# A change to a kernel

A Trainium2 kernel in Tile. Each change is traced through the code before it is run; then its result is given, and at the end why.

## The inputs

From the reference program:

~~~python
D_MODEL = 1024
BATCH = 1
SEQ = 512
DEPTH = 1
DEC_BATCH = 8
DEC_SEQ = 1
PAST_LEN = 2048
PAGE_SIZE = 128
SSM_WIDTH = D_MODEL
SSM_GROUP = 16
SSM_GROUPS = SSM_WIDTH // SSM_GROUP
SSM_STATE = 64
SSM_CHUNK = 128
DT_MIN = 0.001
DT_MAX = 0.1
HEAD_DIM = 64
HEADS_PER_GROUP = 4
DIL_WINDOWS = (128, 512, 2048)
DIL_RATES = (1, 4, 16)
N_DIL_GROUPS = 3
ATTN_HEADS = N_DIL_GROUPS * HEADS_PER_GROUP
ATTN_WIDTH = ATTN_HEADS * HEAD_DIM
SLOT_WIDTH = HEADS_PER_GROUP * HEAD_DIM
Q_BLOCK = 128
ALIBI_MAX_EXP = 8.0
D_FF = 2816
RMS_EPS = 1e-6
IN_WIDTH = SSM_WIDTH + 3 * ATTN_WIDTH + 2 * D_MODEL
kernel_name = "hybrid_s5_dilated_attn_macaron_step"
F32 = jnp.float32
~~~

The reference program's inputs, by name, type and shape:

~~~text
x_prompt: float32 [1, 512, 1024]
x_sample: float32 [8, 1, 1024]
state_ssm_re: float32 [1, 8, 64, 64]
state_ssm_im: float32 [1, 8, 64, 64]
cache_kv_w128: float32 [1, 8, 128, 2, 4, 64]
cache_kv_w512: float32 [1, 8, 512, 2, 4, 64]
cache_kv_w2048: float32 [1, 8, 2048, 2, 4, 64]
ffn1_norm: float32 [1, 1024]
ffn1_w_gate: float32 [1, 1024, 2816]
ffn1_w_up: float32 [1, 1024, 2816]
ffn1_w_down: float32 [1, 2816, 1024]
mix_norm: float32 [1, 1024]
w_in: float32 [1, 1024, 5376]
ssm_lambda_re: float32 [1, 64, 64]
ssm_lambda_im: float32 [1, 64, 64]
ssm_b_re: float32 [1, 64, 64, 16]
ssm_b_im: float32 [1, 64, 64, 16]
ssm_c_re: float32 [1, 64, 16, 64]
ssm_c_im: float32 [1, 64, 16, 64]
ssm_d: float32 [1, 1024]
ssm_log_dt: float32 [1, 64]
w_glu: float32 [1, 1024, 1024]
q_gain: float32 [1, 64]
k_gain: float32 [1, 64]
w_proj_a: float32 [1, 1024, 1024]
w_proj_b: float32 [1, 256, 1024]
w_out: float32 [1, 1024, 1024]
ffn2_norm: float32 [1, 1024]
ffn2_w_gate: float32 [1, 1024, 2816]
ffn2_w_up: float32 [1, 1024, 2816]
ffn2_w_down: float32 [1, 2816, 1024]
~~~

## The kernel

This version passes the check below. Parts that the changes do not touch are left out, as marked.

~~~python
import math
from contextlib import ExitStack
import numpy as np
import concourse.bass as bass
import concourse.tile as tile
from concourse import mybir
from concourse.masks import make_identity
F32 = mybir.dt.float32
F32R = mybir.dt.float32r
I32 = mybir.dt.int32
AF = mybir.ActivationFunctionType
ALU = mybir.AluOpType
AX = mybir.AxisListType
PSUM = bass.MemoryType.PSUM
DRAM = bass.MemoryType.DRAM
D = 1024
DFF = 2816
NT = 520
H = 260
QW = 130
KB = 8
FB = 22
PARTS = ((0, 8), (8, 15), (15, 22))
NP = 32
CW = 144
NC = 136
LENS = (128, 512, 2048)
DILS = (1, 4, 16)
EPS = 1e-6
TCARGS = {"schedule_with_timeline_sim": True}
MAGIC = 12582912.0
K1 = 5
EARLY = 2
SC1, SC2 = 2, 3
NG1, NV = 9, 6
WIN_ORDER = (8, 9, *range(8), *range(10, 20), *range(26, 26 + NG1), *range(20, 26), *range(26 + NG1, 42))
WR, WS, AHEAD = 2, 6, 3
def build(tc, A):
    nc = tc.nc
    V, S, G, T = nc.vector, nc.scalar, nc.gpsimd, nc.tensor
    dma = nc.sync.dma_start
    put = nc.scalar.dma_start
    later = nc.gpsimd.dma_start
    ctx = ExitStack()
    def pool(stack, name, bufs=1, space=None):
        kw = {} if space is None else {"space": space}
        return stack.enter_context(tc.tile_pool(name=name, bufs=bufs, **kw))
    cp = pool(ctx, "cp")
    wp = pool(ctx, "wp")
    xp = pool(ctx, "xp")
    tp = pool(ctx, "tp")
    dp = pool(ctx, "dp", space=DRAM)
    s1p = pool(ctx, "s1p", bufs=2, space=PSUM)
    uD = dp.tile([KB, 128, 4, CW], F32, name="uD")
    xD = dp.tile([KB, 128, NT], F32, name="xD")
    gD = dp.tile([16, 128, NT], F32, name="gD")
    pD = dp.tile([128, NP, 2, 64], F32, name="pD")
    qD = dp.tile([128, NP, 3, 64], F32, name="qD")
    kD = dp.tile([16, 64, 112], F32, name="kD")
    yD = dp.tile([NP, 2, 16, 4, NC], F32, name="yD")
    tokD = dp.tile([3, 8, 768], F32, name="tokD")
    snD = dp.tile([8, 12], F32, name="snD")
    pnD = dp.tile([32, 3], F32, name="pnD")
    state = {"big": None, "copy": None}
    def col(name, shape, ap):
        t = cp.tile(shape, F32, name=name)
        dma(t, ap)
        return t
    def cache_moves():
        for g in (2, 1, 0):
            n = (LENS[g] - 1) * 512
            for b in range(8):
                src = A[f"kv{g}"][b].rearrange("w f -> (w f)")[512:]
                dst = A[f"okv{g}"][b].rearrange("w f -> (w f)")[0:n]
                rows = 512 if g == 2 else 128
                w = n // rows
                src = src.rearrange("(a w) -> a w", w=w)
                dst = dst.rearrange("(a w) -> a w", w=w)
                for a in range(0, rows, 128):
                    yield dst[a:a + 128], src[a:a + 128]
    copies = cache_moves()
    def move_rows(t):
        mv = next(copies, None)
        if mv is not None:
            pace = tp.tile([1, 2], F32, name="pace", tag="pace", bufs=2)
            ins = G.tensor_copy(pace[0:1, 0:1], t[0:1, 0:1])
            with tc.issue_after(ins.ins):
                G.dma_start(mv[0], mv[1])
# ... lines 89 to 106 left out
    class Ring:
        def __init__(self, tiles):
            self.tiles, self.i = tiles, 0
        def next(self):
            t = self.tiles[self.i % len(self.tiles)]
            self.i += 1
            return t
    stream, ahead = units(), []
    raws = Ring([wp.tile([128, 1024], F32, name=f"wr{i}") for i in range(WR)])
    whs = Ring([wp.tile([128, 512], F32R, name=f"wh{i}") for i in range(WS)])
    wls = Ring([wp.tile([128, 512], F32R, name=f"wl{i}") for i in range(WS)])
    def wfetch():
        ap = next(stream, None)
        if ap is None:
            return
        n = ap.shape[1]
        raw = raws.next()
        dma(raw[:, 0:n], ap)
        out = []
        for c in range(0, n, 512):
            w = min(512, n - c)
            h = whs.next()
            l = wls.next()
            S.activation(h[:, 0:w], raw[:, c:c + w], AF.Copy)
            V.tensor_tensor(l[:, 0:w], raw[:, c:c + w], h[:, 0:w], ALU.subtract)
            out.append((h, l))
        ahead.append(out)
    def wnext():
        while len(ahead) < AHEAD:
            n = len(ahead)
            wfetch()
            if len(ahead) == n:
                break
        return ahead.pop(0)
    def bigs(stack, name, n):
        p = pool(stack, name, space=PSUM)
        return Ring([p.tile([128, 2, 512], F32, name=f"{name}{i}") for i in range(n)])
    def big():
        return state["big"].next()
    def mark(i):
        tc.stamp_issue_order_token(i.ins, "products")
    def mm(ps, w, xs, k0=0, k1=None):
        n = len(xs)
        for k in range(k0, n if k1 is None else k1):
            xh, xl = xs[k]
            wh, wl = w[k // 4]
            c = slice(k % 4 * 128, (k % 4 + 1) * 128)
            for j, (a, b) in enumerate(((wh, xh), (wh, xl), (wl, xh))):
                for hf in range(2):
                    i = T.matmul(ps[:, hf, 0:H], lhsT=a[:, c], rhs=b[:, hf * H:(hf + 1) * H],
                                 start=k == 0 and j == 0, stop=k == n - 1 and j == 2)
                    mark(i)
    def two(t):
        return t.rearrange("p (a b) -> p a b", a=2)
    def pv(ps):
        return ps[:, :, 0:H]
    def tmp(tag, bufs=2):
        return tp.tile([128, NT], F32, name="t_" + tag, tag=tag, bufs=bufs)
    def rsqrt(y, v, t, q):
        V.tensor_scalar(t.bitcast(I32), v.bitcast(I32), 1, None, op0=ALU.logical_shift_right)
        V.tensor_scalar(y.bitcast(I32), t.bitcast(I32), -1.0, float(0x5F3759DF), op0=ALU.mult, op1=ALU.add)
        V.tensor_scalar(v, v, -0.5, None, op0=ALU.mult)
        for _ in range(3):
            V.tensor_tensor(q, y, y, ALU.mult)
            V.tensor_tensor(q, q, v, ALU.mult)
            V.scalar_tensor_tensor(y, q, 1.5, y, op0=ALU.add, op1=ALU.mult)
    class Norm:
        def __init__(self, wi):
            self.wi = wi
            self.xs = []
            self.sq = []
        def add(self, x, squares=True):
            m = len(self.xs)
            w = wn[:, self.wi * KB + m:self.wi * KB + m + 1]
            xh = xp.tile([128, NT], F32R, name="xh", tag="xh", bufs=KB)
            xl = xp.tile([128, NT], F32R, name="xl", tag="xl", bufs=KB)
            S.activation(xh, x, AF.Copy, scale=w)
            V.scalar_tensor_tensor(xl, x, w, xh, op0=ALU.mult, op1=ALU.subtract)
            self.xs.append((xh, xl))
            if squares:
                self.add_square(x)
        def add_square(self, x):
            if not self.sq:
                self.acc = tp.tile([128, NT], F32, name="acc", tag="acc", bufs=1)
                S.activation(self.acc, x, AF.Square)
            else:
                sq = tmp("sq")
                S.activation(sq, x, AF.Square)
                V.tensor_tensor(self.acc, self.acc, sq, ALU.add)
            self.sq.append(x)
        def finish(self, mark=lambda i: None):
            self.Q = tp.tile([128, QW], F32, name="Rq", tag="Rq", bufs=1)
            ps = s1p.tile([128, 512], F32, name="s1")
            for q in range(4):
                mark(T.matmul(ps[q * 32:q * 32 + 32, 0:QW], lhsT=ones[:, 0:32], rhs=self.acc[:, q * QW:(q + 1) * QW], start=True, stop=True))
            v, t, x = (tmp(n)[:, 0:QW] for n in "GST")
            V.tensor_scalar(v, ps[:, 0:QW], 1.0 / D, EPS, op0=ALU.mult, op1=ALU.add)
            rsqrt(self.Q, v, t, x)
            R = tp.tile([128, NT], F32, name="R", tag="R", bufs=1)
            for hf in range(2):
                ps = s1p.tile([128, 512], F32, name="s1")
                for q in range(2):
                    r = hf * 64 + q * 32
                    T.matmul(ps[:, q * QW:(q + 1) * QW], lhsT=ident[:, r:r + 1].broadcast_to([128, 128]), rhs=self.Q, start=True, stop=True)
                S.activation(R[:, hf * H:(hf + 1) * H], ps[:, 0:H], AF.Copy)
            return R
    def split(pool_, th, tl, src, bufs, scale=None):
        h = pool_.tile([128, NT], F32R, name=th, tag=th, bufs=bufs)
        l = pool_.tile([128, NT], F32R, name=tl, tag=tl, bufs=bufs)
        if scale is None:
            S.activation(h, src, AF.Copy)
            V.tensor_tensor(l, src, h, ALU.subtract)
        else:
            S.activation(h, src, AF.Copy, scale=scale)
            V.scalar_tensor_tensor(l, src, scale, h, op0=ALU.mult, op1=ALU.subtract)
        return h, l
    def ffn(pf, xs, R, X, last_x, filler, first=()):
        first = list(first)
        def product(tag, early):
            if first:
                ps = first.pop(0)
            else:
                ps = big()
                mm(ps, wnext(), xs)
            t = tmp(tag)
            if early:
                S.activation(two(t), pv(ps), AF.Copy)
                V.tensor_tensor(t, t, R, ALU.mult)
            else:
                V.tensor_tensor(two(t), pv(ps), two(R), ALU.mult)
            return t
        for pi, (m0, m1) in enumerate(PARTS):
            a = []
            for m in range(m0, m1):
# ... lines 241 to 245 left out
                a.append(split(pf, "ah", "al", u, 8))
                for _ in range(2 if m == m0 else 1):
                    move_rows(a[-1][0].bitcast(F32))
                if pi or m:
                    filler()
            for m in range(KB):
                pd = big()
                mm(pd, wnext(), a)
                V.scalar_tensor_tensor(two(X[m]), pv(pd), 0.5, two(X[m]), op0=ALU.mult, op1=ALU.add)
# ... lines 255 to 258 left out
    ffn1 = ExitStack()
    state["big"] = bigs(ffn1, "bigA", 3)
    pf = pool(ffn1, "pf")
    sb = pool(ffn1, "sb")
    wn = col("wn", [128, 3 * KB], A["norms"])
    X = [pf.tile([128, NT], F32, name="x", tag="x", bufs=KB) for m in range(KB)]
    wfetch()
    for m in range(KB):
        dma(X[m], A["xT"][m])
        if m in (1, 3):
            wfetch()
    ones = cp.tile([128, 128], F32, name="ones")
    V.memset(ones, 1.0)
    ident = cp.tile([128, 128], F32, name="ident")
# ... lines 273 to 279 left out
        for ps, w in zip(first, w2):
# ... lines 281 to 287 left out
    def ssm_build():
        t32 = lambda name: sb.tile([128, NP], F32, name=name)
# ... lines 290 to 292 left out
        for g2 in range(2):
            src = A["log_dt"]
            dma(ldt[g2 * 64:(g2 + 1) * 64], bass.AP(tensor=src.tensor, offset=src.offset + g2 * NP, ap=[[0, 64], [1, NP]]))
        bre, bim, cre, cim = (sb.tile([128, NP, 16], F32, name=n) for n in ("bre", "bim", "cre", "cim"))
        for t, n in ((bre, "b_re"), (bim, "b_im"), (cre, "c_re"), (cim, "c_im")):
            dma(t, A[n].rearrange("p (a b) -> p a b", b=16))
        zer = sb.tile([16, 48], F32, name="zer")
        G.memset(zer, 0.0)
        later(kD[:, :, 0:48], zer.unsqueeze(1).broadcast_to([16, 64, 48]))
        dg = sb.tile([16, 64, 16], F32, name="dg")
        dsk = sb.tile([16, 64], F32, name="dsk")
# ... lines 304 to 307 left out
        def exp(out, x):
            V.tensor_scalar(a, x, -87.0, 88.0, op0=ALU.max, op1=ALU.min)
            V.tensor_scalar(b, a, 1.4426950408889634, MAGIC, op0=ALU.mult, op1=ALU.add)
            V.tensor_scalar(b, b, -MAGIC, None, op0=ALU.add)
            V.scalar_tensor_tensor(a, b, -0.693359375, a, op0=ALU.mult, op1=ALU.add)
            V.scalar_tensor_tensor(a, b, 2.12194440054690583e-4, a, op0=ALU.mult, op1=ALU.add)
            V.tensor_scalar(c, a, 1.0 / 5040, None, op0=ALU.mult)
            for n in (720, 120, 24, 6, 2, 1):
                V.scalar_tensor_tensor(c, c, 1.0 / n, a, op0=ALU.add, op1=ALU.mult)
            V.tensor_scalar(e.bitcast(I32), b, 8388608.0, 127 * 8388608.0, op0=ALU.mult, op1=ALU.add)
            V.scalar_tensor_tensor(out, c, 1.0, e, op0=ALU.add, op1=ALU.mult)
# ... lines 319 to 339 left out
        for n in (11, 9, 7, 5, 3):
            s = -1.0 if (n // 2) % 2 else 1.0
            V.scalar_tensor_tensor(c, c, s / fac(n), a, op0=ALU.add, op1=ALU.mult)
        V.scalar_tensor_tensor(c, c, 1.0, th, op0=ALU.add, op1=ALU.mult)
        yield
        V.tensor_scalar(e, a, -1.0 / fac(14), None, op0=ALU.mult)
        for n in (12, 10, 8, 6, 4, 2):
            s = -1.0 if (n // 2) % 2 else 1.0
            V.scalar_tensor_tensor(e, e, s / fac(n), a, op0=ALU.add, op1=ALU.mult)
        wq = [sb.tile([128, NP, 5], F32, name=n) for n in ("wqr", "wqi")]
# ... lines 350 to 370 left out
        def cmul(orr, oi, ar, ai, br, bi, t1, t2):
            V.tensor_tensor(t1, ar, br, ALU.mult)
            V.tensor_tensor(t2, ai, bi, ALU.mult)
            V.tensor_tensor(orr, t1, t2, ALU.subtract)
            V.tensor_tensor(t1, ar, bi, ALU.mult)
            V.tensor_tensor(t2, ai, br, ALU.mult)
            V.tensor_tensor(oi, t1, t2, ALU.add)
# ... lines 378 to 381 left out
        for W in (W4, W32):
# ... lines 383 to 385 left out
            V.tensor_copy(W[1][:, 1], xi)
            if W is W4:
                for sq in (t32("w8r"), t32("w8i")), (t32("w16r"), t32("w16i")), (t32("w32r"), t32("w32i")):
                    cmul(*sq, xr, xi, xr, xi, a, b)
# ... lines 390 to 393 left out
        brr, bri = (sb.tile([128, NP, 16], F32, name=n) for n in ("brr", "bri"))
        t1 = sb.tile([128, 640], F32, name="st1")
        t2 = sb.tile([128, 640], F32, name="st2")
        v3 = lambda t: t[:, 0:512].rearrange("p (a b) -> p a b", b=16)
        bc = lambda t: t.unsqueeze(2).broadcast_to([128, NP, 16])
        cmul(brr, bri, bc(fr), bc(fi), bre, bim, v3(t1), v3(t2))
        yield
        pb = [sb.tile([128, 8, 2, 4, 16], F32, name=n) for n in ("pbr", "pbi")]
        qb = [sb.tile([128, 8, 2, 5, 16], F32, name=n) for n in ("qbr", "qbi")]
        for t in pb + qb:
            G.memset(t, 0.0)
        for qt in range(4):
# ... lines 406 to 408 left out
            def wrev(t):
                w = t[:, pr, 0:4]
                r = bass.AP(tensor=w.tensor, offset=w.offset + 3, ap=[list(w.ap[0]), list(w.ap[1]), [-1, 4], [0, 16]])
                return r
            bb = lambda t: t[:, pr].unsqueeze(2).broadcast_to([128, 8, 4, 16])
            for o, (x0, x1), op in ((pb[0], (brr, bri), ALU.subtract), (pb[1], (bri, brr), ALU.add)):
                V.tensor_tensor(t1v, wrev(wq[0]), bb(x0), ALU.mult)
                V.tensor_tensor(t2v, wrev(wq[1]), bb(x1), ALU.mult)
                for g2 in range(2):
                    r = slice(g2 * 64, g2 * 64 + 64)
                    V.tensor_tensor(o[r, :, g2], t1v[r], t2v[r], op)
                yield
            for ri in range(2):
                for hf in range(2):
                    ps = s1p.tile([128, 512], F32, name="s1")
# ... lines 424 to 426 left out
                    st = sb.tile([128, 512], F32, name="pst", bufs=2)
                    S.activation(st, ps, AF.Copy)
                    for g2 in range(2):
                        r = slice(g2 * 64, g2 * 64 + 64)
                        put(pD[r, qt * 8 + hf * 4:qt * 8 + hf * 4 + 4, ri], st[r].rearrange("p (a b) -> p a b", b=128)[:, :, r])
                yield
# ... lines 433 to 436 left out
            for o, (x0, x1), op in ((qb[0], (cre, cim), ALU.subtract), (qb[1], (cim, cre), ALU.add)):
                V.tensor_tensor(t1v, wb(wq[0]), cb(x0), ALU.mult)
                V.tensor_tensor(t2v, wb(wq[1]), cb(x1), ALU.mult)
                if op == ALU.add:
                    V.tensor_scalar(t1[:, 0:640], t1[:, 0:640], -1.0, None, op0=ALU.mult)
                    op = ALU.subtract
                for g2 in range(2):
                    r = slice(g2 * 64, g2 * 64 + 64)
                    V.tensor_tensor(o[r, :, g2], t1v[r], t2v[r], op)
                yield
            for ri in range(2):
                for g2 in range(2):
                    r = slice(g2 * 64, g2 * 64 + 64)
                    dma(qD[r, pr, ri], qb[ri][r, :, g2].rearrange("p a s c -> p a (s c)")[:, :, 16:80])
            for u in range(2):
                ps = s1p.tile([128, 512], F32, name="s1")
# ... lines 453 to 457 left out
                ks = sb.tile([16, 512], F32, name="ks", bufs=2)
                S.activation(ks, ps[0:16], AF.Copy)
                g0 = (qt * 8 + u * 4) * 2
                k0 = ks.rearrange("p (a b) -> p a b", b=64)[:, :, 0:16]
                V.tensor_tensor(k0, k0, dg[:, g0:g0 + 8], ALU.add)
                dma(kD[:, g0:g0 + 8, 48:112], ks.rearrange("p (a b) -> p a b", b=64))
            yield
        kv_ = kD.rearrange("c (a h) f -> c a h f", h=2)
        for g2 in range(2):
            for s in range(4):
                r0 = g2 * 64 + s * 16
                later(qD[r0:r0 + 16, :, 2], kv_[:, :, g2, (3 - s) * 16:(3 - s) * 16 + 64])
        yield
    W4, W32 = ([cp.tile([128, 2, NP], F32, name=f"{n}{i}") for i in range(2)] for n in ("W4", "W32"))
    A1 = cp.tile([128, 2, NP], F32, name="A1")
    building = ssm_build()
    def fill1():
        next(building, None)
    hold = {}
    def last1(m, x):
        if m == 0:
            hold["n"] = Norm(1)
        dma(xD[m], x)
        hold["n"].add(x)
    ffn(pf, n1.xs, R1, X, last1, fill1, first)
    for _ in building:
        pass
    ffn1.close()
    mid = ExitStack()
    bigB = ExitStack()
    state["big"] = bigs(bigB, "bigB", 2)
    sp = pool(bigB, "sp", bufs=1, space=PSUM)
    qkp = pool(mid, "qkp")
# ... lines 491 to 493 left out
    sel = atp.tile([128, 46], F32, name="sel")
    dma(sel, A["sel"])
    ss = sp.tile([128, 2, 512], F32, name="S2", tag="S2")
    qk = []
    def qk_block(b):
        ps = big()
        mm(ps, wnext(), n2.xs)
        t = qkp.tile([128, NT], F32, name="qk", tag="qk", bufs=12)
        S.activation(two(t), pv(ps), AF.Copy)
        qk.append(t)
        sq = tmp("sq")
        S.activation(sq, t, AF.Square)
        for q in range(4):
            T.matmul(ss[q * 32:q * 32 + 24, 0, 0:QW], lhsT=sel[:, 22 - 2 * b:46 - 2 * b], rhs=sq[:, q * QW:(q + 1) * QW],
                     start=b == 0, stop=b == 11)
    qk_block(0)
    qk_block(1)
    ssm = ExitStack()
    smp = pool(ssm, "smp")
    XS = smp.tile([128, 2, NP, 145], F32, name="XS")
    for ri, n in enumerate(("x0_re", "x0_im")):
        dma(XS[:, ri, :, 0:8], A[n].rearrange("p (a b) -> p a b", b=8))
    V.memset(XS[:, :, :, 8:9], 0.0)
    def uload(u):
        t = smp.tile([128, 4, CW], F32, name="ut", tag="ut", bufs=2)
        later(t, uD[u])
        return t
    mts = Ring([smp.tile([128, 12, 128], F32, name=f"mt{i}") for i in range(3)])
    for t in mts.tiles:
        G.memset(t[0:64, :, 64:128], 0.0)
        G.memset(t[64:128, :, 0:64], 0.0)
    def mload(ap, u, q):
        n = ap.shape[2]
        t = mts.next()
        for g2 in range(2):
            r = slice(g2 * 64, g2 * 64 + 64)
            q(t[r, 0:4 * n, r], ap[r, u * 4:u * 4 + 4].rearrange("p a n c -> p (a n) c"))
        return t
    def bank():
        return s1p.tile([128, 512], F32, name="s1")[:, 0:3 * NC].rearrange("p (a b) -> p a b", b=NC)
    def entry():
        for u in range(NP // 4):
            ut, mp = uload(u), mload(pD, u, dma)
            for a in range(4):
                if a % 2 == 0:
                    ps = big()
                for ri in range(2):
                    mark(T.matmul(ps[:, ri, a % 2 * NC:(a % 2 + 1) * NC], lhsT=mp[:, a * 2 + ri], rhs=ut[:, a, 8:CW], start=True, stop=True))
                if a % 2 == 1:
                    p = u * 4 + a - 1
                    src = ps[:, :, 0:2 * NC].rearrange("p r (a b) -> p r a b", b=NC)
                    S.activation(XS[:, 0, p:p + 2, 9:145], src[:, 0], AF.Copy)
                    V.tensor_copy(XS[:, 1, p:p + 2, 9:145], src[:, 1])
            yield
    entering = entry()
    us = Ring([atp.tile([128, 768], F32, name="us", tag="p", bufs=2)[:, 0:4 * CW].rearrange("p (s t) -> p s t", t=CW) for _ in range(2)])
    for t in us.tiles:
        G.memset(t, 0.0)
    for m in range(KB):
        ps = big()
        mm(ps, wnext(), n2.xs)
        u = us.next()
        for hf, c0, c1 in ((0, 0, 256), (0, 256, 260), (1, 260, 384), (1, 384, 512)):
            o = u[:, c0 // 128:(c1 + 127) // 128, 8 + c0 % 128:8 + (c1 - 1) % 128 + 1]
            src = ps[:, hf, c0 - hf * H:c1 - hf * H]
            r = R2[:, c0:c1]
            if c1 - c0 > 128:
                src, r = (x.rearrange("p (a b) -> p a b", b=128) for x in (src, r))
            else:
                o = o[:, 0]
            V.tensor_tensor(o, src, r, ALU.mult)
        for o in (u[:, 0, 0:8], u[:, 3, NC:CW]):
            V.tensor_tensor(o, ps[:, 1, 512 - H:520 - H], R2[:, 512:520], ALU.mult)
        for s in range(4):
            o = uD[m]
            dma(bass.AP(tensor=o.tensor, offset=o.offset + s * 16 * 4 * CW, ap=[[64 * 4 * CW, 2], [CW, 64], [1, CW]]), u[:, s])
        if m > 1:
            next(entering)
    def scan(p0):
        np_ = NP // 2
        pr = slice(p0, p0 + np_)
        sums = smp.tile([128, 2, np_, 16], F32, name="sums", tag="sums", bufs=1)
        def swap(x):
            return bass.AP(tensor=x.tensor, offset=x.offset + x.ap[1][0],
                           ap=[list(x.ap[0]), [-x.ap[1][0], 2]] + [list(d) for d in x.ap[2:]])
        def advance(out, W, x, add):
            n = 1 if len(x.shape) == 3 else x.shape[3]
            t1, t2 = (tmp(t)[:, 0:2 * np_ * n] for t in "ST")
            w = [c[:, :, pr] for c in W]
            if n == 1:
                t1, t2 = (t.rearrange("p (r a) -> p r a", r=2) for t in (t1, t2))
            else:
                w = [c.unsqueeze(3).broadcast_to([128, 2, np_, n]) for c in w]
                t1, t2 = (t.rearrange("p (r a b) -> p r a b", r=2, b=n) for t in (t1, t2))
            V.tensor_tensor(t1, w[0], x, ALU.mult)
            V.tensor_tensor(t2, w[1], swap(x), ALU.mult)
            V.tensor_tensor(t1, t1, t2, ALU.add)
            V.tensor_tensor(out, add, t1, ALU.add)
        def at(j):
            return XS[:, :, pr, 8 + j:8 + j + 121:8]
        for j in range(1, 8):
            advance(sums, W4, sums if j > 1 else at(1), at(1 + j))
            yield
        for b in range(16):
            advance(XS[:, :, pr, 16 + 8 * b], W32, XS[:, :, pr, 8 + 8 * b], sums[:, :, :, b])
            if b % 4 == 3:
                yield
        for j in range(7):
            advance(at(j + 1), W4, at(j), at(j + 1))
            yield
        x0 = [XS[:, ri, pr, 0:8] for ri in range(2)]
        xn = [XS[:, ri, pr, 137:145] for ri in range(2)]
        t = tmp("S")[:, 0:8 * np_].rearrange("p (a b) -> p a b", b=8)
        ab = lambda ri: A1[:, ri, pr].unsqueeze(2).broadcast_to([128, np_, 8])
        for o, a, b, op in ((0, 0, 0, ALU.add), (0, 1, 1, ALU.subtract), (1, 0, 1, ALU.add), (1, 1, 0, ALU.add)):
            V.tensor_tensor(t, ab(a), x0[b], ALU.mult)
            V.tensor_tensor(xn[o], xn[o], t, op)
        for ri in range(2):
            later(A["ostate"][ri][:, pr], XS[:, ri, pr, 136:145])
        yield
    def scans():
        yield from scan(0)
        yield from scan(NP // 2)
    scanning = scans()
    def fill2(n=1):
        for _ in range(n):
            next(scanning, None)
    for b in range(2, 12):
        qk_block(b)
        if b < 4:
            next(entering, None)
        fill2(SC1 if b > 2 else 0)
    rh = tp.tile([128, NT], F32R, name="rh", tag="acc", bufs=1)[0:24]
    rl = atp.tile([128, NT], F32R, name="rl", tag="d0", bufs=1)[0:24]
    nq = [atp.tile([128, 768], F32, name="nq", tag="p", bufs=2) for _ in range(2)]
    rv, rt, rq, rs = (nq[0][:, i * QW:(i + 1) * QW] for i in range(4))
    V.memset(rv, 1.0)
    for q in range(4):
        r = slice(q * 32, q * 32 + 24)
        V.scalar_tensor_tensor(rv[r], ss[r, 0, 0:QW], 1.0 / 64, n2.Q[r], op0=ALU.mult, op1=ALU.mult)
    V.tensor_tensor(rv, rv, n2.Q, ALU.mult)
    V.tensor_scalar(rv, rv, EPS, None, op0=ALU.add)
    rsqrt(rs, rv, rt, rq)
    V.tensor_tensor(rs, rs, n2.Q, ALU.mult)
    qh, ql = (nq[1][:, i * QW:(i + 1) * QW].bitcast(F32R) for i in range(2))
    S.activation(qh, rs, AF.Copy)
    V.tensor_tensor(ql, rs, qh, ALU.subtract)
    for q in range(4):
        c, r = slice(q * QW, (q + 1) * QW), slice(q * 32, q * 32 + 24)
        S.activation(rh[:, c], qh[r], AF.Copy)
        S.activation(rl[:, c], ql[r], AF.Copy)
    def normalise(b):
        e = atp.tile([24, 128], F32R, name="bco", tag="bco", bufs=2)
        S.activation(e.rearrange("p (a b) -> p a b", b=64), ident[0:24, 2 * b:2 * b + 2].unsqueeze(2).broadcast_to([24, 2, 64]), AF.Copy)
        for hf in range(2):
            c = slice(hf * H, (hf + 1) * H)
            ps = s1p.tile([128, 512], F32, name="s1")
            T.matmul(ps[:, 0:H], lhsT=e, rhs=rh[:, c], start=True, stop=False)
            T.matmul(ps[:, 0:H], lhsT=e, rhs=rl[:, c], start=False, stop=True)
            V.scalar_tensor_tensor(qk[b][:, c], ps[:, 0:H], gains[:, b // 6:b // 6 + 1], qk[b][:, c], op0=ALU.mult, op1=ALU.mult)
        if b >= 6:
            later(A["okT"][b - 6], qk[b][:, 0:512])
    def gate(i):
        ps = big()
        mm(ps, wnext(), n2.xs)
        t = tmp("sq")
        S.activation(two(t), pv(ps), AF.Copy)
        put(gD[i], t)
    def leave():
        for u in range(NP // 4):
            mt, ut, ps = mload(qD, u, later), uload(u), big()
            for a in range(4):
                p = u * 4 + a
                out = ps[:, a // 2, a % 2 * NC:(a % 2 + 1) * NC]
                mark(T.matmul(out, lhsT=mt[:, a * 3], rhs=XS[:, 0, p, 0:NC], start=True, stop=False))
                mark(T.matmul(out, lhsT=mt[:, a * 3 + 1], rhs=XS[:, 1, p, 0:NC], start=False, stop=False))
                mark(T.matmul(out, lhsT=mt[:, a * 3 + 2], rhs=ut[:, a, 0:NC], start=False, stop=True))
            S.activation(XS[:, 0, u * 4:u * 4 + 4, 0:NC].rearrange("p (x a) b -> p x a b", x=2),
                         ps[:, :, 0:2 * NC].rearrange("p x (a b) -> p x a b", b=NC), AF.Copy)
            if u % 2 == 1:
                p = u * 4 - 4
                for g2 in range(2):
                    for t in range(4):
                        r0 = g2 * 64 + t * 16
                        dma(yD[p:p + 8, g2, :, t].rearrange("a k j -> k a j"), XS[r0:r0 + 16, 0, p:p + 8, 0:NC])
            yield
    Rt = atp.tile([128, 5], F32, name="Rt")
    pt = s1p.tile([128, 512], F32, name="s1")
    for r in range(5):
        n = min(128, NT - r * 128)
        T.matmul(pt[0:n, r:r + 1], lhsT=R2[:, r * 128:r * 128 + n], rhs=ident[:, 0:1], start=True, stop=True)
    S.activation(Rt[:, 0:4], pt[:, 0:4], AF.Copy)
    S.activation(Rt[0:8, 4:5], pt[0:8, 4:5], AF.Copy)
    leaving = leave()
    for i in range(NG1):
        gate(i)
        fill2(SC2)
        if i > 4:
            next(leaving, None)
    for _ in scanning:
        pass
    vt = atp.tile([128, 4, 768], F32, name="vt")
    vtok = atp.tile([128, 768], F32, name="vtok", tag="p", bufs=2)[0:8]
    for b in range(6):
        ps = big()
        mm(ps, wnext(), n2.xs)
        v = tmp("sq")
        S.activation(two(v), pv(ps), AF.Copy)
        pt = s1p.tile([128, 512], F32, name="s1")
        for r in range(4):
            T.transpose(pt[:, r * 128:(r + 1) * 128], v[:, r * 128:(r + 1) * 128], ident)
        for r in range(4):
            S.activation(vt[:, r, b * 128:(b + 1) * 128], pt[:, r * 128:(r + 1) * 128], AF.Copy, scale=Rt[:, r:r + 1])
        pt = s1p.tile([128, 512], F32, name="s1")
        T.transpose(pt[0:8, 0:128], v[:, 512:520], ident)
        S.activation(vtok[:, b * 128:(b + 1) * 128], pt[0:8, 0:128], AF.Copy, scale=Rt[0:8, 4:5])
        normalise(2 * b)
        normalise(2 * b + 1)
        if b > 1:
            next(leaving, None)
    later(A["ovt"].rearrange("r p f -> p r f"), vt)
    def new_rows(kv, t):
        for g in range(3):
            later(A[f"okv{g}"][:, LENS[g] - 1, kv * 256:(kv + 1) * 256], t[:, g * 256:(g + 1) * 256])
    new_rows(1, vtok)
    later(tokD[2], vtok)
    for base in (0, 6):
        o = atp.tile([128, 768], F32, name="tok", tag="p", bufs=2)[0:8]
        for hf in range(2):
            pt = s1p.tile([128, 512], F32, name="s1")
            for b in range(3):
                T.transpose(pt[0:8, b * 128:(b + 1) * 128], qk[base + hf * 3 + b][:, 512:520], ident)
            S.activation(o[:, hf * 384:(hf + 1) * 384], pt[0:8, 0:384], AF.Copy)
        later(tokD[base // 6], o)
        if base:
            new_rows(0, o)
    ob = [atp.tile([128, NT], F32, name="ob", tag="ob", bufs=2) for _ in range(2)]
    d1 = atp.tile([128, 256], F32, name="d1")
    dma(d1, A["dist1"])
    def attention(r):
        d0 = atp.tile([128, 512], F32, name="d0", tag="d0", bufs=1)
        dma(d0, A["dist0"][r])
        qc = slice(r * 128, (r + 1) * 128)
        for hp in range(2):
            po = s1p.tile([128, 512], F32, name="s1")
            for h2 in range(2):
# ... lines 740 to 742 left out
                ps = sp.tile([128, 2, 512], F32, name="S2", tag="S2")
                for g in range(3):
                    q, k = qk[g * 2 + hp], qk[6 + g * 2 + hp]
                    kc = slice(0, 512) if g == 0 else qc
                    o = ps[:, 0] if g == 0 else ps[:, 1, (g - 1) * 128:g * 128]
                    T.matmul(o, lhsT=q[pr, qc], rhs=k[pr, kc], start=True, stop=True)
                p = atp.tile([128, 768], F32, name="p", tag="p", bufs=2)
                V.scalar_tensor_tensor(p[:, 0:512], d0, slope, ps[:, 0], op0=ALU.mult, op1=ALU.add)
                V.scalar_tensor_tensor(p[:, 512:768], d1, slope, ps[:, 1, 0:256], op0=ALU.mult, op1=ALU.add)
                st = atp.tile([128, 4], F32, name="st", tag="st", bufs=3)
                V.tensor_reduce(st[:, 0:1], p, AX.X, ALU.max, negate=True)
                S.activation(p, p, AF.Exp, bias=st[:, 0:1], accum_out=st[:, 1:2])
                V.reciprocal(st[:, 2:3], st[:, 1:2])
                S.activation(p, p, AF.Copy, scale=st[:, 2:3])
                pT = atp.tile([128, 6, 128], F32, name="pT", tag="pT", bufs=2)
                for x in range(2):
                    pt = s1p.tile([128, 512], F32, name="s1")
                    for j in range(3):
                        T.transpose(pt[:, j * 128:(j + 1) * 128], p[:, (x * 3 + j) * 128:(x * 3 + j + 1) * 128], ident)
                    S.activation(pT[:, x * 3:x * 3 + 3], pt[:, 0:384].rearrange("p (a b) -> p a b", b=128), AF.Copy)
                for j in range(6):
                    g = max(0, j - 3)
                    rk = j if j < 4 else r
                    T.matmul(po[pr, 0:128], lhsT=vt[:, rk, g * 256 + h * 64:g * 256 + h * 64 + 64], rhs=pT[:, j],
                             start=j == 0, stop=j == 5)
                yield
            S.activation(ob[hp][:, qc], po[:, 0:128], AF.Copy)
    def all_attention():
        for r in range(4):
            yield from attention(r)
    attending = all_attention()
    ys = []
    def y_block(m):
        y = tmp("G")
        src = yD[m * 4:m * 4 + 4].rearrange("a g k t j -> (a g k) t j")
        later(y[:, 0:512].rearrange("p (t j) -> p t j", t=4), src[:, :, 8:NC])
        later(y[:, 512:520], src[:, 0, 0:8])
        q = tmp("T")
        S.activation(q, y, AF.Square)
        V.tensor_scalar(q, q, 0.044715, 1.0, op0=ALU.mult, op1=ALU.add)
        V.tensor_tensor(q, q, y, ALU.mult)
        S.activation(q, q, AF.Tanh, scale=math.sqrt(2.0 / math.pi))
        V.scalar_tensor_tensor(y, q, 1.0, y, op0=ALU.add, op1=ALU.mult)
        ys.append(split(yp, "yh", "yl", y, KB, scale=0.5))
    for i in range(NG1, NG1 + 2):
        gate(i)
        next(attending)
        next(leaving, None)
        next(attending)
    for _ in leaving:
        pass
    ssm.close()
    late = ExitStack()
    yp = pool(late, "yp")
    saps = ExitStack()
    sap = pool(saps, "sap")
    sc = sap.tile([128, 3, 8, 4], F32, name="sc")
    pk = sap.tile([128, 3, 32], F32, name="pk")
    oh = sap.tile([128, 8, 8], F32, name="oh")
    dma(oh, A["oneh"].rearrange("p (a b) -> p a b", b=8))
    sbias = sap.tile([32, 384], F32, name="sbias")
    dma(sbias, A["sbias"])
    def cached(b, kv):
        t = sap.tile([128, 3, 4, 64], F32, name="kvt", tag="kvt", bufs=2)
        for g in range(3):
            src = A[f"kv{g}"][b]
            n = LENS[g] // DILS[g]
            src = src.rearrange("(n d) f -> n d f", d=DILS[g])[:, 0, kv * 256:(kv + 1) * 256]
            dma(t[:, g], src.rearrange("n (h d) -> n h d", d=64))
        return t
    def samples():
        for b in range(8):
            kt = cached(b, 0)
            qb = sap.tile([128, 3, 4, 64], F32, name="qb", tag="qb", bufs=2)
            row = tokD[0, b]
            dma(qb, bass.AP(tensor=row.tensor, offset=row.offset, ap=[[0, 128], [256, 3], [64, 4], [1, 64]]))
            V.tensor_tensor(qb, qb, kt, ALU.mult)
            V.tensor_reduce(sc[:, :, b, :], qb, AX.X, ALU.add)
            yield
        s8 = sap.tile([8, 12], F32, name="s8")
        q8, k8 = (sap.tile([128, 768], F32, name="tok8", tag="qb", bufs=2)[0:8] for _ in range(2))
        later(q8, tokD[0])
        later(k8, tokD[1])
        V.tensor_tensor(q8, q8, k8, ALU.mult)
        V.tensor_reduce(s8, q8.rearrange("p (a b) -> p a b", b=64), AX.X, ALU.add)
        later(snD, s8)
        L = sap.tile([32, 388], F32, name="L")
        st = sap.tile([32, 4], F32, name="sst")
        for b in range(8):
            later(L[b * 4:b * 4 + 4, 384:387], snD[b].rearrange("(g h) -> h g", h=4))
        pt = s1p.tile([128, 512], F32, name="s1")
        for g in range(3):
            T.transpose(pt[0:32, g * 128:(g + 1) * 128], sc[:, g].rearrange("p a b -> p (a b)"), ident)
        V.tensor_tensor(L[:, 0:384], pt[0:32, 0:384], sbias, ALU.add)
        V.tensor_reduce(st[:, 0:1], L[:, 0:387], AX.X, ALU.max, negate=True)
        S.activation(L[:, 0:387], L[:, 0:387], AF.Exp, bias=st[:, 0:1], accum_out=st[:, 1:2])
        V.reciprocal(st[:, 2:3], st[:, 1:2])
        V.tensor_scalar(L[:, 0:387], L[:, 0:387], st[:, 2:3], None, op0=ALU.mult)
        later(pnD, L[:, 384:387])
        pt = s1p.tile([128, 512], F32, name="s1")
        for g in range(3):
            T.transpose(pt[:, g * 32:(g + 1) * 32], L[:, g * 128:(g + 1) * 128], ident[0:32, 0:32])
        V.tensor_copy(pk, pt[:, 0:96].rearrange("p (a b) -> p a b", b=32))
        pn = sap.tile([8, 12], F32, name="pn")
        later(pn, pnD.rearrange("(b h) g -> b (h g)", h=4))
        yield
        v8 = sap.tile([128, 768], F32, name="tok8", tag="qb", bufs=2)[0:8]
        later(v8, tokD[2])
        o8 = sap.tile([8, 256], F32, name="o8")
        for g in range(3):
# ... lines 853 to 857 left out
        for b in range(8):
# ... lines 859 to 862 left out
            s = sap.tile([128, 256], F32, name="pv8", tag="pv8", bufs=2)
            V.tensor_tensor(s, vf[:, 0], vf[:, 1], ALU.add)
            V.tensor_tensor(s, s, vf[:, 2], ALU.add)
            ps = s1p.tile([128, 512], F32, name="s1")
            T.matmul(ps[0:8, 0:256], lhsT=oh[:, b], rhs=s, start=True, stop=True)
            V.tensor_tensor(o8, o8, ps[0:8, 0:256], ALU.add)
            yield
        pt = s1p.tile([128, 512], F32, name="s1")
# ... lines 871 to 876 left out
    for i in range(NG1 + 2, 16):
        gate(i)
        next(attending)
        if len(ys) < KB:
            y_block(len(ys))
        next(attending)
        if len(ys) < KB:
            y_block(len(ys))
        next(sampling, None)
    for _ in attending:
        pass
    ya = []
    for m in range(KB):
        ps = big()
        mm(ps, wnext(), ys)
        s = tmp("S")
# ... lines 893 to 896 left out
        ya.append(split(xp, "xh", "xl", t, KB))
        next(sampling, None)
        next(sampling, None)
    for _ in sampling:
        pass
    saps.close()
    obp = pool(late, "obp")
    obs = [split(obp, "oh_", "ol_", ob[hp], 2) for hp in range(2)]
    mg = []
    for m in range(KB):
        pb = big()
        mm(pb, wnext(), obs)
        pa = big()
        mm(pa, wnext(), ya)
        ga, gb = tmp("G"), tmp("S")
        dma(ga, gD[m])
        dma(gb, gD[8 + m])
        V.tensor_tensor(ga, ga, R2, ALU.mult)
        V.tensor_tensor(gb, gb, R2, ALU.mult)
# ... lines 916 to 924 left out
    for m in range(KB):
        ps = big()
        mm(ps, wnext(), mg)
        x = tmp("T")
        dma(x, xD[m])
        V.tensor_tensor(two(x), pv(ps), two(x), ALU.add)
        dma(xD[m], x)
        n3.add(x)
    late.close()
    mid.close()
    bigB.close()
    state["big"] = bigs(fin, "bigC", 3)
    pf = pool(fin, "pf2")
    X = []
    for m in range(KB):
        x = pf.tile([128, NT], F32, name="x", tag="x", bufs=KB)
        dma(x, xD[m])
        X.append(x)
    R3 = n3.finish()
    def last2(m, x):
        dma(A["oyT"][m], x)
    ffn(pf, n3.xs, R3, X, last2, lambda: None)
    assert next(copies, None) is None
    fin.close()
    ctx.close()
def token_order():
    c = np.arange(512)
    return 4 * (c % 128) + c // 128
def u_order():
    return np.arange(D).reshape(KB, 4, 2, 16).transpose(0, 2, 3, 1).reshape(D)
def consts():
    t = token_order()
    big = np.float32(1e32)
    q = t.reshape(4, 128)
    dist0 = q[:, :, None] - t[None, None, :]
    d0 = np.where((dist0 >= 0) & (dist0 <= 128), dist0.astype(np.float32), big).astype(np.float32)
    w = q[0]
    dd = (w[:, None] - w[None, :]).astype(np.float64)
# ... lines 963 to 980 left out
def wlay(w):
    k, m = w.shape
    return np.ascontiguousarray(w.reshape(k // 128, 128, m // 128, 128).transpose(2, 1, 0, 3)).reshape(m // 128, 128, k)
def prep(inp):
    f = {k: np.asarray(v) for k, v in inp.items()}
    c = np.ascontiguousarray
    x = np.concatenate([f["x_prompt"][0][token_order()], f["x_sample"][:, 0]], 0)
    pp = lambda a: c(a.reshape((NP, 2) + a.shape[1:]))
    a = {
        "xT": c(x.T).reshape(KB, 128, NT),
        "norms": c(np.concatenate([f[n][0].reshape(KB, 128).T for n in ("ffn1_norm", "mix_norm", "ffn2_norm")], 1)),
        "gains": c(np.stack([np.concatenate([f[n][0]] * 2) for n in ("q_gain", "k_gain")], 1)),
        "dskip": c(f["ssm_d"][0].reshape(64, 16).T),
        "log_dt": c(f["ssm_log_dt"][0].reshape(NP, 2).T),
        "wg1": wlay(f["ffn1_w_gate"][0]), "wu1": wlay(f["ffn1_w_up"][0]), "wd1": wlay(f["ffn1_w_down"][0]),
        "wg2": wlay(f["ffn2_w_gate"][0]), "wu2": wlay(f["ffn2_w_up"][0]), "wd2": wlay(f["ffn2_w_down"][0]),
# ... lines 997 to 999 left out
    for n in ("re", "im"):
        a["lam_" + n] = c(pp(f["ssm_lambda_" + n][0]).transpose(1, 2, 0)).reshape(128, NP)
        a["b_" + n] = c(pp(f["ssm_b_" + n][0]).transpose(1, 2, 0, 3)).reshape(128, NP * 16)
        a["c_" + n] = c(pp(f["ssm_c_" + n][0]).transpose(1, 3, 0, 2)).reshape(128, NP * 16)
        s = f["state_ssm_" + n][0].reshape(8, NP, 2, 64)
        a["x0_" + n] = c(s.transpose(2, 3, 1, 0)).reshape(128, NP * 8)
    for g, w in enumerate(LENS):
        a[f"kv{g}"] = c(f[f"cache_kv_w{w}"][0].reshape(8, w, 512))
    a.update(consts())
    return a
OUTS = {
    "oyT": (KB, 128, NT), "ostate": (2, 128, NP, 9), "okT": (6, 128, 512), "ovt": (4, 128, 768),
    "okv0": (8, 128, 512), "okv1": (8, 512, 512), "okv2": (8, 2048, 512),
}
def post(r):
# ... lines 1015 to 1018 left out
    ys = c(y[512:])[:, None]
    st = r["ostate"].reshape(2, 2, 64, NP, 9)
    pst = [c(st[i, :, :, :, 0].transpose(2, 0, 1)).reshape(1, 1, 64, 64) for i in range(2)]
    sst = [c(st[i, :, :, :, 1:].transpose(3, 2, 0, 1)).reshape(1, 8, 64, 64) for i in range(2)]
# ... lines 1023 to 1028 left out
def kernel(**inputs):
    import concourse.bacc as bacc
    from concourse.bass_utils import run_bass_kernel_spmd
    arrays = prep(inputs)
    nc = bacc.Bacc("TRN2", target_bir_lowering=False, num_devices=1)
    aps = {n: nc.dram_tensor("in_" + n, a.shape, mybir.dt.from_np(a.dtype), kind="ExternalInput").ap() for n, a in arrays.items()}
    for n, s in OUTS.items():
        aps[n] = nc.dram_tensor("out_" + n, s, F32, kind="ExternalOutput").ap()
    with tile.TileContext(nc, schedule_with_timeline_sim=True) as tc:
        build(tc, aps)
    r = run_bass_kernel_spmd(nc, [{"in_" + n: a for n, a in arrays.items()}], core_ids=[0])
    return post({n: r.results[0]["out_" + n] for n in OUTS})
~~~

## The check

Each version is built for the chip and then run in the instruction-level simulator with its race detector on. The run must end, and the outputs must be finite and agree with the reference within bounds. A version can fail by a data race, a semaphore race, a deadlock, NaN or inf, wrong values, a read of memory that it has not written, or a refusal by the build. The simulator fills memory that was never written with NaN and refuses most reads of bytes that still belong to an earlier tile. Tile gives a tile its slot at its first write; tiles of one tag take their slots in the order in which the code first writes them, while other ready work may be reordered; a deadlock over slots is found when the kernel is built. The race detector takes semaphore waits and drains, with what follows from them, as order. Queue order serves between TensorE's matmuls and transposes, except in the row-tile case below; on another engine it does not order a compute instruction's write after an earlier compute instruction's read, whatever the distance. It also counts as data races, when nothing orders them, two engines on one PSUM bank and 32-partition quadrant, reads included; two matmuls from different row tiles of one tiling mode into one bank and quadrant; and two Pool instructions in which different Q7 cores both read or both write the same 16 partitions, the cores being counted from each operand's start partition. A wait on an engine's compute instruction covers its earlier compute instructions. Most reads of SBUF or PSUM bytes last written under another tensor's name are refused, padding included.

## Change 1, to the kernel above

~~~diff
--- before.py
+++ after.py
@@ -31,7 +31,8 @@
 MAGIC = 12582912.0
 K1 = 5
 EARLY = 2
-SC1, SC2 = 2, 3
+SC = 1.85
+LV = (22, 23, 24, 25, 28, 29, 30, 31)
 NG1, NV = 9, 6
 WIN_ORDER = (8, 9, *range(8), *range(10, 20), *range(26, 26 + NG1), *range(20, 26), *range(26 + NG1, 42))
 WR, WS, AHEAD = 2, 6, 3
@@ -572,7 +573,7 @@
     def scan(p0):
         np_ = NP // 2
         pr = slice(p0, p0 + np_)
-        sums = smp.tile([128, 2, np_, 16], F32, name="sums", tag="sums", bufs=1)
+        sums = smp.tile([128, 2, np_, 16], F32, name="sums", tag="sums", bufs=2)
         def swap(x):
             return bass.AP(tensor=x.tensor, offset=x.offset + x.ap[1][0],
                            ap=[list(x.ap[0]), [-x.ap[1][0], 2]] + [list(d) for d in x.ap[2:]])
@@ -596,7 +597,7 @@
             yield
         for b in range(16):
             advance(XS[:, :, pr, 16 + 8 * b], W32, XS[:, :, pr, 8 + 8 * b], sums[:, :, :, b])
-            if b % 4 == 3:
+            if b % 2:
                 yield
         for j in range(7):
             advance(at(j + 1), W4, at(j), at(j + 1))
@@ -612,17 +613,46 @@
             later(A["ostate"][ri][:, pr], XS[:, ri, pr, 136:145])
         yield
     def scans():
-        yield from scan(0)
-        yield from scan(NP // 2)
+        lo, hi = scan(0), scan(NP // 2)
+        for order in ((lo,) * 7, (lo, hi) * 8, (lo, hi) * 7 + (hi,), (lo,), (hi,) * 8):
+            for x in order:
+                next(x, None)
+                yield
     scanning = scans()
-    def fill2(n=1):
-        for _ in range(n):
+    paced = {"n": 0, "s": 0, "l": 0}
+    def pace(n=1):
+        paced["n"] += n
+        while paced["s"] < paced["n"] * SC:
             next(scanning, None)
+            paced["s"] += 1
+        while paced["l"] < 8 and LV[paced["l"]] <= paced["n"]:
+            next(leaving)
+            paced["l"] += 1
+    def leave():
+        for u in range(NP // 4):
+            mt, ut, ps = mload(qD, u, later), uload(u), big()
+            for a in range(4):
+                p = u * 4 + a
+                out = ps[:, a // 2, a % 2 * NC:(a % 2 + 1) * NC]
+                mark(T.matmul(out, lhsT=mt[:, a * 3], rhs=XS[:, 0, p, 0:NC], start=True, stop=False))
+                mark(T.matmul(out, lhsT=mt[:, a * 3 + 1], rhs=XS[:, 1, p, 0:NC], start=False, stop=False))
+                mark(T.matmul(out, lhsT=mt[:, a * 3 + 2], rhs=ut[:, a, 0:NC], start=False, stop=True))
+            S.activation(XS[:, 0, u * 4:u * 4 + 4, 0:NC].rearrange("p (x a) b -> p x a b", x=2),
+                         ps[:, :, 0:2 * NC].rearrange("p x (a b) -> p x a b", b=NC), AF.Copy)
+            if u % 2 == 1:
+                p = u * 4 - 4
+                for g2 in range(2):
+                    for t in range(4):
+                        r0 = g2 * 64 + t * 16
+                        dma(yD[p:p + 8, g2, :, t].rearrange("a k j -> k a j"), XS[r0:r0 + 16, 0, p:p + 8, 0:NC])
+            yield
+    leaving = leave()
+    pace(2)
     for b in range(2, 12):
         qk_block(b)
         if b < 4:
             next(entering, None)
-        fill2(SC1 if b > 2 else 0)
+        pace()
     rh = tp.tile([128, NT], F32R, name="rh", tag="acc", bufs=1)[0:24]
     rl = atp.tile([128, NT], F32R, name="rl", tag="d0", bufs=1)[0:24]
     nq = [atp.tile([128, 768], F32, name="nq", tag="p", bufs=2) for _ in range(2)]
@@ -659,24 +689,6 @@
         t = tmp("sq")
         S.activation(two(t), pv(ps), AF.Copy)
         put(gD[i], t)
-    def leave():
-        for u in range(NP // 4):
-            mt, ut, ps = mload(qD, u, later), uload(u), big()
-            for a in range(4):
-                p = u * 4 + a
-                out = ps[:, a // 2, a % 2 * NC:(a % 2 + 1) * NC]
-                mark(T.matmul(out, lhsT=mt[:, a * 3], rhs=XS[:, 0, p, 0:NC], start=True, stop=False))
-                mark(T.matmul(out, lhsT=mt[:, a * 3 + 1], rhs=XS[:, 1, p, 0:NC], start=False, stop=False))
-                mark(T.matmul(out, lhsT=mt[:, a * 3 + 2], rhs=ut[:, a, 0:NC], start=False, stop=True))
-            S.activation(XS[:, 0, u * 4:u * 4 + 4, 0:NC].rearrange("p (x a) b -> p x a b", x=2),
-                         ps[:, :, 0:2 * NC].rearrange("p x (a b) -> p x a b", b=NC), AF.Copy)
-            if u % 2 == 1:
-                p = u * 4 - 4
-                for g2 in range(2):
-                    for t in range(4):
-                        r0 = g2 * 64 + t * 16
-                        dma(yD[p:p + 8, g2, :, t].rearrange("a k j -> k a j"), XS[r0:r0 + 16, 0, p:p + 8, 0:NC])
-            yield
     Rt = atp.tile([128, 5], F32, name="Rt")
     pt = s1p.tile([128, 512], F32, name="s1")
     for r in range(5):
@@ -684,14 +696,9 @@
         T.matmul(pt[0:n, r:r + 1], lhsT=R2[:, r * 128:r * 128 + n], rhs=ident[:, 0:1], start=True, stop=True)
     S.activation(Rt[:, 0:4], pt[:, 0:4], AF.Copy)
     S.activation(Rt[0:8, 4:5], pt[0:8, 4:5], AF.Copy)
-    leaving = leave()
     for i in range(NG1):
         gate(i)
-        fill2(SC2)
-        if i > 4:
-            next(leaving, None)
-    for _ in scanning:
-        pass
+        pace()
     vt = atp.tile([128, 4, 768], F32, name="vt")
     vtok = atp.tile([128, 768], F32, name="vtok", tag="p", bufs=2)[0:8]
     for b in range(6):
@@ -709,8 +716,7 @@
         S.activation(vtok[:, b * 128:(b + 1) * 128], pt[0:8, 0:128], AF.Copy, scale=Rt[0:8, 4:5])
         normalise(2 * b)
         normalise(2 * b + 1)
-        if b > 1:
-            next(leaving, None)
+        pace()
     later(A["ovt"].rearrange("r p f -> p r f"), vt)
     def new_rows(kv, t):
         for g in range(3):
@@ -786,11 +792,10 @@
         ys.append(split(yp, "yh", "yl", y, KB, scale=0.5))
     for i in range(NG1, NG1 + 2):
         gate(i)
+        pace(2)
         next(attending)
-        next(leaving, None)
         next(attending)
-    for _ in leaving:
-        pass
+    assert next(leaving, None) is None and next(scanning, None) is None
     ssm.close()
     late = ExitStack()
     yp = pool(late, "yp")
~~~

### Trace

**Step 1. Hunks in order.**
- Constants: `SC1, SC2` go; `SC = 1.85` and `LV` with eight thresholds arrive.
- `sums`: tag "sums" in `smp` goes from `bufs=1` to `bufs=2`.
- The b loop of `scan` yields on `b % 2`, not on `b % 4 == 3`.
- `scans` interleaves two generators, `lo` (p 0..15) and `hi` (p 16..31). `fill2` becomes `pace`, which also steps `leaving`. `leave` moves up unchanged in body, `pace(2)` runs before the qk loop, and `pace()` follows each qk block.
- The old `leave` and `leaving = leave()` go; the gate loop calls `pace()`; the `for _ in scanning` drain goes.
- V blocks call `pace()` instead of stepping `leaving` for b > 1.
- The two gates before `ssm.close()` call `pace(2)`; the `for _ in leaving` drain becomes an assert before `ssm.close()`.

**Step 2. Names.** Is any removed name still used? `fill2`, `SC1` and `SC2` have no use left in the printed lines. `pace` calls `leaving`, bound by `leaving = leave()` just ahead of `pace(2)`. `pace = tp.tile(...)` in `move_rows` is a local there. `leave` uses `mload`, `uload`, `big`, `mark` and `XS`, all bound earlier. `wnext` is called by neither generator, so the weight order is unchanged.

**Step 3. Counting the scan.** One `scan` yields 7 (first j loop) + 8 (odd b of 16) + 7 (second j loop) + 1 = 23 times. `scans` runs 7 + 16 + 15 + 1 + 8 = 47 steps. `lo` gets 7+8+7+1 = 23. `hi` gets 8+8+8 = 24, of which the last finds it exhausted and takes the default of `next(x, None)`. Both finish: `lo` ends at step 39, `hi` at step 46.

**Step 4. Does a scan start before its entries are written?** The m loop runs `next(entering)` for m = 2..7, so units 0..5 are in XS, p 0..23. `pace(2)` gives n=2, bound 3.7, four steps, all `lo`, needing p 0..15, units 0..3. At b=2 unit 6 comes first, then n=3, bound 5.55, six steps. At b=3 unit 7 comes first, then n=4, bound 7.4, eight steps; step 8 is still `lo`. `hi` first runs at step 9, when n=5. By then `next(entering, None)` at b=2 and b=3 has written all 32 p. Column 8 is the early memset and columns 0..7 are the x0 loads. Every read has its writer ahead of it in code order.

**Step 5. Does `leave` read states too early?** Values of n: 12 after the qk loop, 21 after nine gates, 22..27 over the six V blocks, then 29 and 31.
- First trip: n=22, bound 40.7, 41 scan steps, then u=0. `lo` ended at step 39, so p 0..3 are final.
- Middle: n=23, 24, 25 give u=1, 2, 3, all in `lo`'s half. At n=25 the bound 46.25 makes s=47, so `hi` is done too.
- Last: n=29 meets thresholds 28 and 29, giving u=4 and 5; n=31 gives u=6 and 7.

Inside `pace` the scan loop precedes the leave loop, so the order also holds within a call. All eight units run and `next(leaving)` is called exactly eight times, without StopIteration.

**Step 6. Overwriting XS.** `leave` writes `XS[:, 0, u*4:u*4+4, 0:NC]`, columns 0..135. While u=0..2 run, `hi` still works, but on p 16..31. `lo`'s x0 reads (columns 0..7) and its ostate DMA (columns 136..144) were written in code at step 39. The yD copies at u=1 and u=3 read p 0..7 and 8..15, already overwritten with outputs as intended. Tile derives the waits from these accesses; no hand-made semaphore goes away with the removed blocks.

**Step 7. Temporaries of two live generators.** `advance` takes `tmp("S")` and `tmp("T")` afresh on each call and finishes with them before returning; no yield lies inside it. The final part of `scan` takes its "S" tile and consumes it before the yield. Only `sums` lives across yields. With `hi` starting at step 9 while `lo` still reads its sums until step 23, two slots are needed, and `bufs=2` supplies exactly two for the only two allocations. One slot would have been a cycle; two are not.

**Step 8. PSUM and issue order.** `s1p` 2 banks, bigB 2×2, sp 2: eight, unchanged. `leave` takes `big()` after a V block, when that block's `ps` has been copied by `S.activation(two(v), pv(ps), AF.Copy)`. In the two gates before `ssm.close()` it comes after `gate(i)`, whose copy is also written. Within a bank of `leave`, each accumulation group closes with `stop=True` before the next column range opens, so the second `start=True` clears bits of a finished sum; the Trainium skill's PSUM page says that bits are cleared, not data. The marked "products" order follows code order, and every input of a marked matmul is produced earlier in code, so no cycle forms through its inputs.

**Step 9. mts and ut.** `entry` ends before the first `leave`, so the ring of three is used in sequence; `mload` writes only diagonal blocks, with zeros elsewhere from the memset. "ut" has two slots, each freed by the matmuls of its unit. Sound.

**Step 10. Space.** `sums` adds 2·16·16·4 = 2048 bytes per partition. Is there room? Bytes, padded to 32:
- wp: 8192 + 12288 + 12288 = 32768. xp: 16·2080 = 33280.
- tp: acc 2080, sq 4160, Rq 544, R 2080, G/S/T 12480, pace 64 = 21408.
- qkp: 12·2080 = 24960.
- atp: p 6144, d0 2080, vt 12288, Rt 32, d1 1024, st 96, pT 6144, ob 4160, bco 1024, sel 192 = 33184.
- smp: XS 37120, ut 4608, mt 18432, sums 4096 = 64256.
- cp: wn 96, ones 512, ident 512, gains 32 (its shape inferred), W4/W32 1024, A1 256 = 2432.

Sum 212288. The Trainium skill's SBUF page gives about 208 KiB usable, about 212,800: roughly 500 bytes left. Tiles in left-out lines could eat into that, and the limit is approximate. The printed sum fits, so this stays a risk rather than a finding.

**Step 11. The end.** The assert compares `next(...)` with None. Since both generators yield None, it could not catch unfinished work, but step 5 shows both are finished by n=31. `ssm.close()` then follows all uses of XS. `y_block` reads yD only in the next loop, after u=7's copies.

**Step 12. Forecast.** No ordering, value or slot fault was found. The riskiest new access is `leave` u=0 reading XS at n=22 while `hi` is unfinished; it is closed by `while paced["s"] < paced["n"] * SC` reaching 41 steps against `lo`'s 39. The remaining doubt is the roughly 500-byte SBUF margin, which would show as a build refusal. A pass is expected.

Verdict before the run: it passes the check (chance of passing: 77 in 100).

### Result

The version passed the check.

## Why change 1 passed

A near version produced NaN or inf:

~~~text
output 0 (1, 512, 1024): relative error 2.123e-02 (under 2e-2 is asked for); farthest at (0, 56, 584): -53.76295852661133 for -11.493965148925781
output 1 (8, 1, 1024): relative error 1.544e-05 (under 2e-2 is asked for); farthest at (1, 0, 923): -151.4339141845703 for -151.45704650878906
output 2 (1, 1, 64, 64): relative error nan (under 2e-2 is asked for); farthest at (0, 0, 32, 0): nan for -0.0182925034314394; 2048 of 4096 elements are not finite
output 3 (1, 1, 64, 64): relative error nan (under 2e-2 is asked for); farthest at (0, 0, 32, 0): nan for -0.013712955638766289; 2048 of 4096 elements are not finite
[cut]
~~~

From that version to this one:

~~~diff
--- before.py
+++ after.py
@@ -32,6 +32,6 @@
 K1 = 5
 EARLY = 2
-SC = 1.6
-LV = (18, 19, 20, 21, 24, 25, 26, 27)
+SC = 1.85
+LV = (22, 23, 24, 25, 28, 29, 30, 31)
 NG1, NV = 9, 6
 WIN_ORDER = (8, 9, *range(8), *range(10, 20), *range(26, 26 + NG1), *range(20, 26), *range(26 + NG1, 42))
@@ -793,9 +793,8 @@
     for i in range(NG1, NG1 + 2):
         gate(i)
+        pace(2)
         next(attending)
-        next(leaving, None)
         next(attending)
-    for _ in leaving:
-        pass
+    assert next(leaving, None) is None and next(scanning, None) is None
     ssm.close()
     late = ExitStack()
~~~

The weak place is whether `pace` finishes each scan before `leave` reads its half of XS, and both by the end, since no drain remains. The rule comes from the code: the scan runs only as far as `while paced["s"] < paced["n"] * SC` takes it.

Here n is 12 after the qk blocks, 21 after nine gates, 27 after the V blocks, then 29 and 31. With SC 1.85, 41 steps stand at n=22, past step 39, `lo`'s last, when `leave` first reads p 0..3. At n=25 all 47 have run, so `hi` (done at step 46) precedes u=4 at n=29.

The near version stopped at n=27: 27 × 1.6 = 43.2, so 44 steps. `hi` had 21 of its 23, and its last part, with `later(A["ostate"][ri][:, pr], ...)`, never ran. That is p 16..31, groups 32..63: exactly 2048 elements per output, from index 32, as the message says.

Its LV also began at 18, with 29 steps done. `lo` had 18 of the 22 it needs for its states, so `leave` read unfinished states; likely that is output 0's 2.123e-02. The larger SC, the later LV and the two `pace(2)` calls remove both faults. The assert does not: an unfinished generator also yields None.

On a chip. No chip run of this version is shown, and a pass in the simulator leaves that open.

The trace in hindsight. Step 5 decided it: 41 steps at n=22 and 47 at n=25, recounted and right. One slip: step 7 says "`lo` still reads its sums until step 23"; `lo` takes steps 8, 10, ..., 22 in the interleave, so its last read is at 22 and step 23 is `hi`'s. Two slots are still needed. The one-slot cycle claimed there was not run. Step 10's 212288 bytes adds up, but rested on an inferred `gains` and unseen tiles; the pass settles that the space suffices. Step 11 was right that the assert catches nothing.

To carry over. When explicit drains of generators give way to paced stepping, count the total steps granted against the yields needed, and the steps done at each consumer's threshold; an assert that `next(g, None) is None` proves nothing where the generator yields None.
